# A change to a kernel

A Trainium2 kernel in raw Bass. Each change is traced through the code before it is run; then its result is given, and at the end why.

## The inputs

From the reference program:

~~~python
D_MODEL = 1024
BATCH = 1
SEQ = 256
DEPTH = 2
N_EVEN = (DEPTH + 1) // 2
N_ODD = DEPTH // 2
D_FF = 2816
RMS_EPS = 1e-6
ROPE_THETA = 10000.0
GLA_HEADS = 4
GLA_DK = 64
GLA_DV = 128
GLA_GATE_RANK = 16
GLA_GATE_TAU = 16.0
GLA_CHUNK = 64
POOL_WINDOWS = (2, 4, 8, 16)
POOL_GROUPS = 4
POOL_GROUP_DIM = 128
POOL_DIM = POOL_GROUPS * POOL_GROUP_DIM
ATT_HEADS = 8
ATT_KV_HEADS = 2
ATT_HEAD_DIM = 128
IDX_HEADS = 4
IDX_DIM = 64
TOPK_MAX = 256
Q_BLOCK = 128
EVEN_SIZES = (GLA_HEADS * GLA_DK, GLA_HEADS * GLA_DK, GLA_HEADS * GLA_DV, GLA_HEADS * GLA_DV, GLA_GATE_RANK, POOL_DIM)
EVEN_IN = sum(EVEN_SIZES)
EVEN_SPLITS = tuple(int(s) for s in np.cumsum(EVEN_SIZES)[:-1])
EVEN_MIX = GLA_HEADS * GLA_DV + POOL_DIM
ODD_SIZES = (ATT_HEADS * ATT_HEAD_DIM, ATT_KV_HEADS * ATT_HEAD_DIM, ATT_KV_HEADS * ATT_HEAD_DIM, IDX_HEADS * IDX_DIM, IDX_DIM, IDX_HEADS)
ODD_IN = sum(ODD_SIZES)
ODD_SPLITS = tuple(int(s) for s in np.cumsum(ODD_SIZES)[:-1])
DEPTH_2 = 1
def setup_inputs(seed=0):
    out = dict(first_inputs(seed))
    for name, value in second_inputs(seed + 1).items():
        if name != "x":
            out[name + "_2"] = value
    return out
def setup_inputs(seed=0):
    import zlib
    import numpy as np
    out = dict(_drawn_inputs(seed))
    spreads = {}
    factors = {'ffn2_norm': 3.265,
     'gla_out_norm': 3.535,
     'pool_scale': 2.679,
     'ffn1_norm_2': 6.562,
     'mix_norm_2': 8.0,
     'mla_q_lat_norm_2': 8.0,
     'mla_kv_lat_norm_2': 8.0,
     'mla_q_nope_gain_2': 8.0,
     'mla_q_rope_gain_2': 8.0,
     'mla_k_nope_gain_2': 8.0,
     'mla_k_rope_gain_2': 8.0,
     'fox_q_gain_2': 8.0,
     'fox_k_gain_2': 8.0,
     'b_gate_2': 37.188,
     'ffn2_norm_2': 7.416}
    for name, (base, spread) in spreads.items():
        noise = np.random.default_rng([zlib.crc32(name.encode()), seed]).standard_normal(out[name].shape)
        drawn = base * np.exp(spread * noise) if base else spread * noise
        out[name] = __import__('jax').numpy.asarray(drawn.astype(out[name].dtype))
    for name, factor in factors.items():
        out[name] = (out[name] * factor).astype(out[name].dtype)
    return out
~~~

## The kernel

This version passes the check below. Parts that the changes do not touch are left out, as marked.

~~~python
from contextlib import ExitStack
import numpy as np
import concourse.bass as bass
from concourse import mybir
ALU = mybir.AluOpType
ACT = mybir.ActivationFunctionType
AX = mybir.AxisListType.X
F32 = mybir.dt.float32
F32R = mybir.dt.float32r
I32 = mybir.dt.int32
D = 1024
FF = 2816
# ... lines 13 to 19 left out
def constants():
    t = np.arange(128)
    ident = np.eye(128, dtype=np.float32)
    masks = [np.tile(np.eye(128, dtype=np.int32), (1, 2))]
    for s in LEVELS:
        i = t[(t // s) % 2 == 1]
        m = (t[:, None] // (2 * s) == i[None, :] // (2 * s)) & ((t[:, None] // s) % 2 == 0)
        masks.append(np.tile(m.astype(np.int32), (1, 2)))
    masks = np.ascontiguousarray(np.concatenate(masks, axis=1))
# ... lines 29 to 49 left out
    return {"c_ident": ident, "c_masks": masks, "c_win0": win0, "c_win1": win1,
# ... lines 51 to 53 left out
        self.sem, self.step, self.count, self.at, self.known = sem, step, 0, {}, False
    def mark(self, *names):
        self.count += self.step
        for n in names:
            assert self.at.get(n) == (self.count if self.known else None), n
            self.at[n] = self.count
        return self.sem
# ... lines 61 to 69 left out
    def wait_ge(self, sem, value):
        if self.seen.get(sem.name, 0) < value:
            self.seen[sem.name] = value
            self.e.wait_ge(sem, value)
class Counting:
    def op(self, *args, **kwargs):
        return self
    matmul = transpose = copy = mul = activation = tensor_tensor = tensor_scalar = tensor_copy = op
# ... lines 78 to 85 left out
        self.act, self.key, self.k_off, self.at = act, key, k_off, {}
# ... lines 87 to 90 left out
class Ffn:
    def __init__(self, name, x, gate, g0, up, u0, down, XT):
        self.name, self.x = name, x
        chunks = [(c, min(512, FF - c)) for c in range(0, FF, 512)]
        self.g = [Job(f"{name}g{i}", gate, full_blocks(D), [(g0 + c, n)], XT, ("xt", x)) for i, (c, n) in enumerate(chunks)]
        self.u = [Job(f"{name}u{i}", up, full_blocks(D), [(u0 + c, n)], XT, ("xt", x)) for i, (c, n) in enumerate(chunks)]
        self.d = [Job(f"{name}d{i}", down, full_blocks(FF), [(512 * i, 512)], None, (name, "ht")) for i in range(2)]
    def order(self):
        g, u = self.g, self.u
        o = [(g[0], 0), (u[0], 0), (g[0], 1), (u[0], 1)]
        for c in range(1, 6):
            o += [(g[c], 0), (g[c], 1), (u[c], 0), (u[c], 1)]
        return o + [(d, i) for d in self.d for i in range(6)]
# ... lines 104 to 111 left out
def both(job):
    return [(job, i) for i in range(len(job.blocks))]
def bc(ap, dim, n):
    a = ap.unsqueeze(dim)
    shape = list(a.shape)
    shape[dim] = n
    return a.broadcast_to(shape)
def program(nc, T, out):
    with ExitStack() as ctx:
# ... lines 121 to 124 left out
        ps = ctx.enter_context(nc.psum_tensor("ps", [128, 8, 512], F32))
# ... lines 126 to 137 left out
        s_turn = signal("s_turn")
        s_act = signal("s_act")
        s_dve = signal("s_dve")
# ... lines 141 to 146 left out
        X = sb("X", [128, 2, D])
        XT = Turned(sb("xt_hi", [128, 8, 256], F32R), sb("xt_lo", [128, 8, 256], F32R))
# ... lines 149 to 158 left out
        RS = sb("RS", [128, 2])
# ... lines 160 to 163 left out
        def col_jobs(name, w, K, ranges, act, key):
            return [Job(f"{name}{i}", w, full_blocks(K), [r] if isinstance(r, tuple) else r, act, key)
                    for i, r in enumerate(ranges)]
        wi1, wo1, wi2, wo2 = (T[n] for n in ("ffn1_wi", "ffn1_wo", "ffn2_wi", "ffn2_wo"))
        a1 = Ffn("a1", "in", wi1[0], 0, wi1[0], FF, wo1[0], XT)
        a2 = Ffn("a2", "gla", wi2[0], 0, wi2[0], FF, wo2[0], XT)
        b1 = Ffn("b1", "a2", wi1[1], 0, wi1[1], FF, wo1[1], XT)
# ... lines 171 to 178 stand in the diff
        di, dk, dq0, dq1, dv = col_jobs("dsa", T["odd_w_in"][0], D,
                                        [(1536, 324), (1024, 256), (0, 512), (512, 512), (1280, 256)], XT, ("xt", "b1"))
        d_out = col_jobs("dsa_out", T["odd_w_out"][0], D, [(0, 512), (512, 512)], YT, ("yt", "dsa"))
        lat, fq, fk, fv, *gate2 = col_jobs("mla", T["w_in_2"][0], D, [[(0, 352), (1888, 8)], (352, 512), (864, 512), (1376, 512)]
                                           + [(1896 + 512 * i, 512) for i in range(4)], XT, ("xt", "c1"))
        qb = [Job(f"qb{i}", T["mla_w_qb_2"][0], [(0, 2, (128, 64))], [c], YT, ("yt", "lat")) for i, c in enumerate([(0, 512), (512, 256)])]
        kvb = [Job(f"kvb{i}", T["mla_w_kvb_2"][0], [(0, 1, 128)], [(512 * i, 512)], YT, ("yt", "lat"), 2) for i in range(2)]
        bm = col_jobs("bm", T["w_branch_mla_2"][0], 512, [(0, 512), (512, 512)], YT, ("yt", "mla"))
        bf = col_jobs("bf", T["w_branch_fox_2"][0], 512, [(0, 512), (512, 512)], YT, ("yt", "fox"))
        for j in bf:
            j.k_off = 4
# ... lines 190 to 196 stand in the diff
                + together(lat, fq) + both(fk) + [(fv, 0), (qb[0], 0), (fv, 1), (qb[1], 0)]
                + [(gate2[0], 0), (kvb[0], 0), (gate2[0], 1), (kvb[1], 0)] + both(gate2[1]) + both(gate2[2]) + both(gate2[3])
                + [(bf[0], 0), (bf[1], 0), (bm[0], 0), (bm[1], 0)] + together(*c_out) + c2.order())
        for v, (job, i) in enumerate(plan):
            job.at[i] = v
        def pieces(v):
            job, i = plan[v]
# ... lines 204 to 208 left out
        class Pair:
            def __init__(self, name):
                i = pair_of[name]
                self.ap = ps[:, 2 * i:2 * i + 2, :]
                self.flat = self.ap.rearrange("p b n -> p (b n)")
        gcols, at = {}, 0
# ... lines 215 to 232 left out
        for name, src, n in gain_rows:
# ... lines 234 to 252 left out
        gains_of = {"in": lambda kt: G0[:, kt:kt + 1], "a1": lambda kt: gain("mx", kt), "gla": lambda kt: gain("f2", kt),
# ... lines 254 to 272 left out
        with ExitStack() as sc:
            a1.room(lambda *a: sb(*a, c=sc))
        early.close()
        with ExitStack() as sc:
            masks = sb("g_masks", [128, 1152], I32, sc)
# ... lines 278 to 282 left out
            AL = sb("g_al", [128, 2, 16], F32, sc)
            ALT = sb("g_alt", [16, 256], F32, sc)
            QK = sb("g_qk", [128, 2, 512], F32, sc)
# ... lines 286 to 288 left out
            gQT = sb("g_qt", [128, 2, 256], F32, sc)
            gKT = sb("g_kt", [128, 2, 256], F32, sc)
# ... lines 291 to 295 left out
            Kx = sb("g_kx", [128, 2, 2, 256], F32, sc)
            Qx = sb("g_qx", [128, 2, 2, 128], F32, sc)
            ST = sb("g_st", [128, 4, 2, 128], F32, sc)
            STX = sb("g_stx", [128, 4, 128], F32, sc)
# ... lines 300 to 327 left out
        final_gain = sb("final_gain", [128, D], F32, fin)
# ... lines 329 to 333 left out
        with ExitStack() as sc:
# ... lines 335 to 338 left out
            FQ = sb("m_fq", [128, 2, 512], F32, sc)
            FK = sb("m_fk", [128, 2, 512], F32, sc)
# ... lines 341 to 357 left out
        def rope_parts(x, heads, f0, step, f, spare, tt):
            cos, sin, nsin = (bc(trig[:, tt, i, f0:f0 + step * (f - 1) + 1:step], 1, heads) for i in range(3))
# ... lines 360 to 368 left out
        before_rs = {"in": None, "a1": "in", "gla": "a1", "a2": "gla", "b1": "a2", "dsa": "b1", "b2": "dsa",
                     "fin": "b2", "c1": "fin", "mla": "c1"}
        def sync(e):
            q = Waits(e)
            def load(v):
                job, i = plan[v]
# ... lines 375 to 378 left out
                if isinstance(nr, tuple):
                    (c0, wd), = job.cols
                    for j, n in enumerate(nr):
                        e.dma_start(raw[0:n, v % RAW, j * wd:(j + 1) * wd], job.w[k0 + 128 * j:k0 + 128 * j + n, c0:c0 + wd]).then_inc(
# ... lines 383 to 386 left out
                for c0, n in job.cols:
                    src = job.w[k0:k0 + nk * nr, c0:c0 + n].rearrange("(k p) n -> p k n", p=nr)
                    e.dma_start(slot[:, :, at:at + n], src).then_inc(s.mark((v, c0), *([v] if at + n == job.width else [])), 16)
                    at += n
            def load_first():
                job, _ = plan[0]
                c0, n = job.cols[0]
                for j in range(4):
                    e.dma_start(raw[:, 0, j * n:(j + 1) * n], job.w[128 * j:128 * j + 128, c0:c0 + n]).then_inc(s_first[j].mark(0), 16)
# ... lines 396 to 407 left out
            for name, src, n in gain_rows:
                g = gcols[name]
                e.dma_start(rows[g:g + n, 0:src.shape[1]], src).then_inc(s_rows.mark(name), 16)
            for c in (64, 72):
                e.dma_start(rows[n_rows - 1:n_rows, c:c + 8], T["fox_b_f_2"]).then_inc(s_rows.mark(*(["all"] if c == 72 else [])), 16)
            for v in range(3, len(plan)):
# ... lines 414 to 420 left out
        def tensor(e):
            q = Waits(e)
            idle = [(0, ()), (1, ()), (2, ()), (3, ())]
            def take(name):
                i, emptied = idle.pop(0)
                for mark in emptied:
                    q.wait_ge(*mark)
                pair_of[name] = i
                return Pair(name)
            def give(name, *emptied):
                idle.append((pair_of[name], emptied))
            def steps(job, i, j0=0, j1=4):
                v = job.at[i]
                k0, nk, _ = job.blocks[i]
                pair = take(job.name) if i == 0 and j0 == 0 else Pair(job.name)
                wd, end = job.width, i == len(job.blocks) - 1
                order = [(j, tt) for j in range(j0, min(j1, nk)) for tt in range(2)]
                if v == len(plan) - 1:
                    order = [(j, tt) for tt in range(2) for j in range(nk)]
                for j, tt in order:
                    kt, n = k0 // 128 + j + job.k_off, job.rows(i, j)
                    q.wait_ge(*s_dve[job.key, kt])
                    q.wait_ge(*s_lo[v, j])
                    hi_w, lo_w = (w[0:n, v % SPLIT, j * wd:(j + 1) * wd] for w in (whi, wlo))
                    h, l = (a[0:n, kt, 128 * tt:128 * tt + 128] for a in (job.act.hi, job.act.lo))
                    o = pair.ap[:, tt, 0:wd]
                    e.matmul(o, h, hi_w, start=i == 0 and j == 0, stop=False)
                    e.matmul(o, h, lo_w, start=False, stop=False)
                    t = e.matmul(o, l, hi_w, start=False, stop=end and j == nk - 1)
                    if j == nk - 1:
                        t.then_inc(s_mm.mark((v, tt), *([(job.name, tt)] if end else [])), 1)
            def turn(name, sources, key, kt0):
                pair = take(name)
# ... lines 454 to 459 left out
            def turn_x(x, n):
                q.wait_ge(*(s_x[n]["x"] if x == "in" else s_dve["x", x, n, 1]))
                turn(("xt", x, n), [[X[:, tt, (4 * n + b) * 128:(4 * n + b + 1) * 128] for tt in range(2)] for b in range(4)], ("xt", x), 4 * n)
            def ffn(f):
                name, g, u, d = f.name, f.g, f.u, f.d
                def flip(c):
                    pair = take(("h", name, c))
# ... lines 467 to 482 left out
                for c in range(1, 6):
# ... lines 484 to 486 left out
                    if f is a1 and c == 3:
# ... lines 488 to 490 left out
                    if f is a1 and c == 2:
# ... lines 492 to 511 left out
            def gain_turn():
                pair = take("gains")
# ... lines 514 to 516 left out
            def position_turn():
                pair = take("pos")
# ... lines 519 to 521 left out
            def scores(at, g, queries, keys, scale_rows):
                name = at.name
                p1, p0 = take((name, "s", g, 1)), take((name, "s", g, 0))
# ... lines 525 to 534 left out
            def probabilities(at, g, i):
                name = at.name
                a, b = take((name, "p", g, 0)), take((name, "p", g, 1))
# ... lines 538 to 548 left out
            def values(at, g, v, width, key, kt0):
                name = at.name
                pair = take((name, "v", g))
# ... lines 552 to 560 left out
                give((name, "v", g), s_dve[key, kt0 + 4 // per - 1])
            def gla():
                def decays():
                    pair = take("alt")
                    q.wait_ge(*s_act["al"])
                    for tt in range(2):
# ... lines 567 to 572 stand in the diff
                    for hp in range(2):
                        t = e.matmul(pair.ap[:, hp, 0:256], gw[:, 128 * hp:128 * hp + 128], ALT[:, :], start=True, stop=True)
                    t.then_inc(s_turn.mark("z"), 1)
# ... lines 576 to 582 stand in the diff
                                            QK[:, tt, 128 * c:128 * c + 128], ident[:, :])
                    t.then_inc(s_turn.mark("qkt"), 1)
                    give("qkt", s_act["gqt"], s_dve["gkt"])
                def diagonal():
                    pair = take(("lv", 0))
                    q.wait_ge(*s_act["gqt"])
                    q.wait_ge(*s_dve["gkt"])
                    for r in range(2):
                        for hp in range(2):
                            for tt in range(2):
                                p, tk = slice(64 * r, 64 * r + 64), slice(128 * tt, 128 * tt + 128)
                                c0 = 512 * r + 256 * hp + 128 * tt
                                t = e.matmul(pair.flat[:, c0:c0 + 128], gKT[p, hp, tk], gQT[p, hp, tk], start=True, stop=True)
                    t.then_inc(s_turn.mark(("lv", 0)), 1)
# ... lines 597 to 608 stand in the diff
                            for tt in range(2):
# ... lines 610 to 616 stand in the diff
                    for g in range(4):
                        o = pair.flat[:, 256 * g:256 * g + 256]
                        e.matmul(o, U[:, 0, 128 * g:128 * g + 128], win0[:, g, :], start=True, stop=False)
                        t = e.matmul(o[:, 128:256], U[:, 1, 128 * g:128 * g + 128], win1[:, g, :], start=False, stop=True)
                    t.then_inc(s_turn.mark("pools"), 1)
                    give("pools", s_act["pt"])
                def pool_mix():
                    pair = take("mixp")
                    q.wait_ge(*s_act["pt"])
                    for g in range(4):
                        t = e.matmul(pair.flat[:, 256 * g:256 * g + 256], pw[:, g, :], PT[:, g, :], start=True, stop=True)
                    t.then_inc(s_turn.mark("mixp"), 1)
# ... lines 629 to 642 stand in the diff
                diagonal()
                steps(gv, 0, 1)
                level(1)
                level(2)
                pools()
                steps(gv, 1)
                level(3)
                level(4)
                pool_mix()
                give(gv.name, s_act["gv"])
# ... lines 653 to 662 stand in the diff
                for tt in range(2):
                    for h in range(4):
                        hh = (h % 2) * 2 + h // 2
                        c = slice(128 * h, 128 * h + 128)
                        o = pair.ap[:, tt, c]
                        t = e.matmul(o, ST[:, hh, tt, :], V[:, tt, c], start=True, stop=tt == 0)
                        if tt == 1:
                            t = e.matmul(o, STX[:, hh, :], V[:, 0, c], start=False, stop=True)
                    t.then_inc(s_turn.mark(("go", tt)), 1)
                give("go", s_dve["O"])
                steps(g_out[0], 0)
                steps(g_out[1], 0, 0, 2)
                q.wait_ge(*s_dve["O"])
                turn("got", [[O[:, tt, 128 * h:128 * h + 128] for tt in range(2)] for h in range(4)], ("yt", "gla"), 0)
                steps(g_out[1], 0, 2)
                steps(g_out[0], 1)
                give(g_out[0].name, s_dve["x", "gla", 0, 1])
                steps(g_out[1], 1, 0, 3)
                turn_x("gla", 0)
                steps(g_out[1], 1, 3)
                give(g_out[1].name, s_dve["x", "gla", 1, 1])
            def dsa():
                def index_turn():
                    a, b = take("iq"), take("ik")
# ... lines 687 to 697 left out
                def index_scores():
                    p1, p0 = take(("is", 1)), take(("is", 0))
# ... lines 700 to 708 left out
                def key_turn():
                    pair = take("dkt")
# ... lines 711 to 717 left out
                def query_turn(n):
                    pair = take(("dqt", n))
# ... lines 720 to 722 left out
                    for h in range(4):
                        for tt in range(2):
                            c0 = 512 * n + 128 * h
                            t = e.transpose(pair.flat[:, 256 * h + 128 * tt:256 * h + 128 * tt + 128], dQ[:, tt, c0:c0 + 128], ident[:, :])
# ... lines 727 to 778 left out
            def mla():
                def lat_turn():
                    q.wait_ge(*s_act["lat"])
                    turn("latt", [[LAT[:, tt, c:c + n] for tt in range(2)] for c, n in ((0, 128), (128, 64), (192, 128))], ("yt", "lat"), 0)
                    pair = take("ft")
# ... lines 784 to 788 left out
                def head_turn(name, buf, at_, n, g):
                    pair = take(name)
                    for h in range(4):
                        for tt in range(2):
                            c0 = at_(4 * g + h)
                            t = e.transpose(pair.flat[0:n, 256 * h + 128 * tt:256 * h + 128 * tt + 128], buf[:, tt, c0:c0 + n], ident[:, :])
# ... lines 795 to 810 left out
                def rope_key_turn():
                    pair = take("krt")
# ... lines 813 to 912 left out
            def mixed_turn(n):
                q.wait_ge(*s_dve["mixed", n])
                src = (FQ, FK)[n]
                turn(("mixt", n), [[src[:, tt, 128 * b:128 * b + 128] for tt in range(2)] for b in range(4)], ("xt", "mixed"), 4 * n)
            q.wait_ge(*s_const["all"])
            pair = take("g0")
# ... lines 919 to 921 left out
            ffn(a1)
            gla()
# ... lines 924 to 930 left out
        def scalar(e):
            q = Waits(e)
            at_unit = [0]
            def unit():
                v = at_unit[0]
                at_unit[0] += 1
                if v < len(plan):
                    for js, n, c in pieces(v):
                        high(v, js, n, c)
# ... lines 940 to 944 left out
            def turned(name, act, kt0, gains, rows=(128,) * 4):
                pair = Pair(name)
                q.wait_ge(*s_turn[name])
                for b in range(0, len(rows), 2):
                    for i in range(b, min(b + 2, len(rows))):
                        n = rows[i]
                        t = e.mul(act.hi[0:n, kt0 + i, :], pair.flat[0:n, 256 * i:256 * i + 256], 1.0 if gains is None else gains(i)[0:n, :])
                    t.then_inc(s_act.mark((name, "hi", b)), 1)
            def turn_x(x, n):
                q.wait_ge(*s_dve["g0" if x == "in" else "gains"])
                turned(("xt", x, n), XT, 4 * n, lambda i: gains_of[x](4 * n + i))
# ... lines 956 to 963 left out
            def scaled(name, dst, job, rs, lo=0, hi=None):
                q.wait_ge(*s_mm[job.name, 1])
                pair = Pair(job.name)
                for tt in range(2):
                    t = e.mul(dst(tt), pair.ap[:, tt, lo:hi or job.width], rs[:, tt:tt + 1])
                t.then_inc(s_act.mark(name), 1)
            def ffn(f):
                name, g, u = f.name, f.g, f.u
                def silus(c):
                    s, w = c % 2, g[c].width
                    pair = Pair(g[c].name)
# ... lines 975 to 978 left out
                    for tt in range(2):
                        e.activation(f.SG[:, s, tt, 0:w], pair.ap[:, tt, 0:w], ACT.Silu,
                                     scale=RS[:, tt:tt + 1]).then_inc(s_act.mark(("silu", name, c, tt)), 1)
                def flip(c):
                    nq = g[c].width // 128
                    pair = Pair(("h", name, c))
# ... lines 985 to 991 left out
                if f is a1:
# ... lines 993 to 1000 left out
                for c in range(1, 6):
# ... lines 1002 to 1004 left out
                    if f is a1 and c == 3:
# ... lines 1006 to 1037 left out
            def probabilities(at, g, before=None):
# ... lines 1039 to 1042 left out
                e.copy(at.P0[:, :, :], Pair((name, "p", g, 0)).flat.rearrange("p (h t) -> p h t", h=4)).then_inc(s_act.mark((name, "P0", g)), 1)
            def gla():
                def level_weights(lv):
                    s, w = (LEVELS + [128])[lv - 1], lv % 2
                    dv = Df[:, w, :, :].rearrange("p h (n w) -> p (h n) w", w=2 * s)
                    ev = Ex[:, w, :, :].rearrange("p h (n w) -> p (h n) w", w=2 * s)
                    q.wait_ge(*s_dve["df", lv])
                    if lv > 2:
                        q.wait_ge(*s_pool["qx", lv - 2])
                    e.activation(ev[:, :, 0:s], dv[:, :, 0:s], ACT.Exp, scale=-1.0).then_inc(s_act.mark(("ex", lv, 0)), 1)
                    e.activation(ev[:, :, s:2 * s], dv[:, :, s:2 * s], ACT.Exp).then_inc(s_act.mark(("ex", lv, 1)), 1)
                unit()
                turn_x("a1", 1)
                unit()
# ... lines 1057 to 1071 stand in the diff
                scaled("gu", lambda tt: U[:, tt, :], gu, RS)
                unit()
                level_weights(3)
                level_weights(4)
                q.wait_ge(*s_turn["pools"])
                e.copy(PT[:, :, :], Pair("pools").flat.rearrange("p (g t) -> p g t", g=4)).then_inc(s_act.mark("pt"), 1)
# ... lines 1078 to 1081 left out
                scaled("gv", lambda tt: V[:, tt, :], gv, RS)
# ... lines 1083 to 1086 left out
                scaled("gg", lambda tt: GA[:, tt, :], gg, RS)
                q.wait_ge(*s_act["gg"])
# ... lines 1089 to 1091 left out
                pair = Pair("go")
                for i in range(8):
# ... lines 1094 to 1096 left out
                    q.wait_ge(*s_act["gsq", i - 4] if i >= 4 else s_act["sq", "a1", 1, 1])
# ... lines 1098 to 1102 left out
                squares("gla", 0)
                unit()
                turn_x("gla", 0)
                squares("gla", 1)
            def dsa():
                def query_turn(n):
                    q.wait_ge(*s_turn["dqt", n])
                    e.copy(dQT[:, 4 * n:4 * n + 4, :], Pair(("dqt", n)).flat.rearrange("p (h t) -> p h t", h=4)).then_inc(s_act.mark(("dqt", n)), 1)
# ... lines 1111 to 1115 left out
                scaled("di", lambda tt: Iq[:, tt, :], di, RS)
                unit()
                scaled("dk", lambda tt: dK[:, tt, :], dk, RS)
                unit()
                q.wait_ge(*s_turn["iq"])
                e.copy(QIT[:, :, :], Pair("iq").flat[0:64, :].rearrange("p (h t) -> p h t", h=4)).then_inc(s_act.mark("qit"), 1)
                q.wait_ge(*s_turn["ik"])
                e.copy(KIT[:, :], Pair("ik").flat[0:64, 0:256]).then_inc(s_act.mark("kit"), 1)
                for tt, dst in ((1, R1), (0, R0)):
                    w = 128 * (tt + 1)
                    q.wait_ge(*s_turn["is", tt])
                    e.activation(dst[:, :, :], Pair(("is", tt)).flat[:, 0:4 * w].rearrange("p (h s) -> p h s", h=4),
# ... lines 1128 to 1130 left out
                e.copy(dKT[:, :, :], Pair("dkt").flat[:, 0:512].rearrange("p (g t) -> p g t", g=2)).then_inc(s_act.mark("dkt"), 1)
                scaled(("dq", 0), lambda tt: dQ[:, tt, 0:512], dq0, RS)
                unit()
                unit()
                scaled(("dq", 1), lambda tt: dQ[:, tt, 512:1024], dq1, RS)
# ... lines 1136 to 1139 left out
                scaled("dv", lambda tt: dV[:, tt, :], dv, RS)
# ... lines 1141 to 1153 left out
            def mla():
# ... lines 1155 to 1164 left out
                def fox_turn(g):
                    for name, dst, scale in (("fxq", mQT, 0.125), ("fxk", mKT, gain("fxg", 0, 64))):
                        q.wait_ge(*s_turn[name, g])
                        e.mul(dst[0:64, 4 * g:4 * g + 4, :], Pair((name, g)).flat[0:64, :].rearrange("p (h t) -> p h t", h=4),
                              scale).then_inc(s_act.mark((name, g)), 1)
                def mla_turn(g):
                    q.wait_ge(*s_turn["m_", "s", ("f", 1), 0])
                    q.wait_ge(*s_turn["mq", g])
                    e.copy(mQT[:, 4 * g:4 * g + 4, :], Pair(("mq", g)).flat[0:96, :].rearrange("p (h t) -> p h t", h=4)).then_inc(s_act.mark(("mq", g)), 1)
                    q.wait_ge(*s_turn["mk", g])
                    e.mul(mKT[0:64, 4 * g:4 * g + 4, :], Pair(("mk", g)).flat[0:64, :].rearrange("p (h t) -> p h t", h=4),
# ... lines 1176 to 1182 left out
                scaled("lat", lambda tt: LAT[:, tt, :], lat, RS)
                scaled("fq", lambda tt: FQ[:, tt, :], fq, RS)
                q.wait_ge(*s_act["lat"])
                for tt in range(2):
                    for i, (c0, n) in enumerate(((0, 192), (192, 128), (320, 32))):
                        q.wait_ge(*s_act.now())
                        e.activation(junk[:, 0:n], LAT[:, tt, c0:c0 + n], ACT.Square,
# ... lines 1190 to 1194 left out
                scaled("fk", lambda tt: FK[:, tt, :], fk, RS)
# ... lines 1196 to 1203 left out
                scaled(("qf", 0), lambda tt: QF[:, tt, 0:512], qb[0], r_lat)
                unit()
                scaled("fv", lambda tt: FV[:, tt, :], fv, RS)
                unit()
                fox_turn(0)
                scaled(("qf", 1), lambda tt: QF[:, tt, 512:768], qb[1], r_lat)
# ... lines 1210 to 1214 left out
                scaled(("kv", 0), lambda tt: KVF[:, tt, 0:512], kvb[0], r_lat[:, 2:4])
# ... lines 1216 to 1219 left out
                scaled(("kv", 1), lambda tt: KVF[:, tt, 512:1024], kvb[1], r_lat[:, 2:4])
# ... lines 1221 to 1229 left out
                e.copy(mKT[64:96, :, :], bc(Pair("krt").ap[64:96, 0, 0:256], 1, 8)).then_inc(s_act.mark("krt"), 1)
# ... lines 1231 to 1250 left out
                turned(("mixt", 0), XT, 0, None)
                unit()
                unit()
                turned(("mixt", 1), XT, 4, None)
# ... lines 1255 to 1260 left out
            pcs = pieces(0)
            high(0, *pcs[0])
            at_unit[0] = 1
            turn_x("in", 0)
            for p in pcs[1:]:
                high(0, *p)
            unit()
            ffn(a1)
            gla()
# ... lines 1270 to 1276 left out
        def vector(e):
# ... lines 1278 to 1282 left out
            def unit():
                v = at_unit[0]
                at_unit[0] += 1
                if v < len(plan):
                    ps_ = pieces(v)
                    for p in ps_:
                        low(v, *p, done=p is ps_[-1])
            def low(v, js, n, c, done):
                q.wait_ge(*s_hi[v, js[0]])
                e.tensor_tensor(wlo[0:n, v % SPLIT, c], raw[0:n, v % RAW, c], whi[0:n, v % SPLIT, c].bitcast(F32),
                                ALU.subtract).then_inc(s_lo.mark(*[(v, j) for j in js], *([(v, "all")] if done else [])), 1)
            def turned(name, key, act, kt0, gains, rows=(128,) * 4):
                pair = Pair(name)
                for b in range(0, len(rows), 2):
                    q.wait_ge(*s_act[name, "hi", b])
                    for i in range(b, min(b + 2, len(rows))):
                        n = rows[i]
                        src, h, l = pair.flat[0:n, 256 * i:256 * i + 256], act.hi[0:n, kt0 + i, :], act.lo[0:n, kt0 + i, :]
                        if gains is None:
                            t = e.tensor_tensor(l, src, h.bitcast(F32), ALU.subtract)
                        else:
                            t = e.scalar_tensor_tensor(l, src, gains(i)[0:n, :], h.bitcast(F32), ALU.mult, ALU.subtract)
                        t.then_inc(s_dve.mark((key, kt0 + i)), 1)
            def turn_x(x, n):
                turned(("xt", x, n), ("xt", x), XT, 4 * n, lambda i: gains_of[x](4 * n + i))
            def rsqrt(src, n, scales, dst, name):
                v, a, b, y = nv[:, 0:n], na[:, 0:n], nb[:, 0:n], ny[:, 0:n]
                q.wait_ge(*norm_done[0])
                for c, m, s in scales:
                    e.tensor_scalar(nv[:, c:c + m], src[:, c:c + m], s, EPS, ALU.mult, ALU.add).then_inc(s_dve.mark(), 1)
# ... lines 1313 to 1326 left out
            def row_scale(x, dst, name):
# ... lines 1328 to 1332 left out
                rsqrt(ssum[:, :], 2, [(0, 2, 1.0 / D)], dst[:, :], name)
            def add_to_x(version, n, job, scale, turned_x, squared):
                pair = Pair(job.name)
                q.wait_ge(*s_turn["xt", turned_x, n])
# ... lines 1337 to 1341 left out
            def ffn(f, rs=None):
                name, g, u, d = f.name, f.g, f.u, f.d
                rs = rs or f.x
                def combine(c):
                    s, w = c % 2, g[c].width
                    pair = Pair(u[c].name)
# ... lines 1348 to 1350 left out
                    for tt in range(2):
                        q.wait_ge(*s_act["silu", name, c, tt])
                        e.scalar_tensor_tensor(f.H[:, s, tt, 0:w], pair.ap[:, tt, 0:w], RS[:, tt:tt + 1], f.SG[:, s, tt, 0:w],
                                               ALU.mult, ALU.mult).then_inc(s_dve.mark(("H", name, c, tt)), 1)
                def flip(c):
                    nq = g[c].width // 128
                    pair = Pair(("h", name, c))
                    for tt in range(2):
                        q.wait_ge(*s_act["hh", name, c, tt])
                        hh, ll = (a[:, 4 * c:4 * c + nq, 128 * tt:128 * tt + 128] for a in (f.hT.hi, f.hT.lo))
                        src = pair.ap[:, tt, 0:128 * nq].rearrange("p (q t) -> p q t", q=nq)
                        names = [((name, "ht"), 4 * c + i) for i in range(nq)] if tt == 1 else []
                        e.tensor_tensor(ll, src, hh.bitcast(F32), ALU.subtract).then_inc(s_dve.mark(*names), 1)
# ... lines 1364 to 1366 left out
                if f is a1:
                    row_scale("in", RS, ("rs", "in"))
# ... lines 1369 to 1375 left out
                for c in range(1, 6):
# ... lines 1377 to 1379 left out
                    if f is a1 and c == 3:
# ... lines 1381 to 1383 left out
                    if f is a1 and c == 2:
# ... lines 1385 to 1397 left out
                if f is not c2 and f is not b2:
                    row_scale(name, RS, ("rs", name))
            def second_scale():
                row_scale("b2", RF, "rf")
                q.wait_ge(*s_mix["fin"])
                for m in range(2):
                    q.wait_ge(*s_turn["xt", "b2", m])
# ... lines 1405 to 1409 left out
            def third_scale():
                row_scale("fin", RS, "rs_fin")
                after_mine()
                e.tensor_tensor(RS[:, :], RS[:, :], RF[:, :], ALU.mult).then_inc(s_dve.mark(("rs", "b2")), 1)
            def all_gains():
                q.wait_ge(*s_turn["gains"])
                e.tensor_copy(G[:, 0:n_rows], Pair("gains").ap[:, 0, 0:n_rows]).then_inc(s_dve.mark(), 1)
# ... lines 1417 to 1420 left out
            def rotation_tables():
# ... lines 1422 to 1424 left out
                e.tensor_copy(pos[:, :], Pair("pos").flat[:, 0:4]).then_inc(s_dve.mark("pos"), 1)
# ... lines 1426 to 1456 left out
            def rotate(x, heads, f0, step, f, spare, tt, name):
# ... lines 1458 to 1460 left out
                for dst, src, table in parts:
                    e.tensor_tensor(dst, src, table, ALU.mult).then_inc(s_dve.mark(), 1)
                after_mine()
                e.tensor_tensor(x, a, b, ALU.add).then_inc(s_dve.mark(name), 1)
            def logits(at, g, i, scale, over, before=None):
                name = at.name
                for tt in (1, 0):
# ... lines 1468 to 1472 left out
                    src = Pair((name, "s", g, tt)).flat[:, 0:4 * w].rearrange("p (h s) -> p h s", h=4)
                    e.scalar_tensor_tensor(L, src, scale, bc(over[:, tt, 0:w], 1, 4), ALU.mult, ALU.add).then_inc(s_dve.mark((name, "L", g, tt)), 1)
# ... lines 1475 to 1487 left out
            def probabilities(at, g, before=None):
# ... lines 1489 to 1492 left out
                e.tensor_copy(at.P1[:, :, :], Pair((name, "p", g, 1)).flat[:, 0:512].rearrange("p (h t) -> p h t", h=4)).then_inc(s_dve.mark((name, "P1", g)), 1)
            def gla():
                def level_in(lv):
                    s, w = (LEVELS + [128])[lv - 1], lv % 2
                    n = 256 // s
                    bv = B[:, :, :].rearrange("p h (n w) -> p (h n) w", w=2 * s)
                    dv_ = Df[:, w, :, :].rearrange("p h (n w) -> p (h n) w", w=2 * s)
                    if lv > 2:
                        q.wait_ge(*s_act["ex", lv - 2, 1])
# ... lines 1502 to 1513 stand in the diff
                        e.copy_predicated(ST[:, :, :, :].rearrange("p h a i -> p h (a i)"), m, src).then_inc(s_dve.mark(("picked", 0)), 1)
                        return
# ... lines 1516 to 1522 stand in the diff
                    e.copy_predicated(o, mm, sr).then_inc(s_dve.mark(("picked", lv)), 1)
                unit()
                turn_x("a1", 1)
                unit()
                unit()
                unit()
# ... lines 1529 to 1534 stand in the diff
                                    ALU.add).then_inc(s_dve.mark(*(["z"] if hp else [])), 1)
                log_sigmoid(Z[:, :, :], E[:, :, :], 1.0 / 16.0, "z")
                q.wait_ge(*s_pool["ones"])
# ... lines 1538 to 1545 stand in the diff
                unit()
                place(0)
                place(1)
                level_in(3)
                place(2)
                level_in(4)
                unit()
                place(3)
                level_in(5)
                place(4)
                level_in(6)
                turned("mixp", ("yt", "gla"), YT, 4, lambda i: gain("psc", i))
                unit()
                place(5)
# ... lines 1560 to 1568 stand in the diff
                for tt in range(2):
                    for h in range(4):
                        c = slice(128 * h, 128 * h + 128)
                        e.scalar_tensor_tensor(O[:, tt, c], Pair("go").ap[:, tt, c], r8[:, 4 * tt + h:4 * tt + h + 1], GA[:, tt, c],
                                               ALU.mult, ALU.mult).then_inc(s_dve.mark(*(["O"] if (tt, h) == (1, 3) else [])), 1)
                unit()
                unit()
                turned("got", ("yt", "gla"), YT, 0, lambda i: gain("gon", i))
                unit()
                add_to_x("gla", 0, g_out[0], 1.0, "a1", "a1")
                unit()
                turn_x("gla", 0)
                add_to_x("gla", 1, g_out[1], 1.0, "a1", "a1")
                row_scale("gla", RS, ("rs", "gla"))
            def dsa():
# ... lines 1584 to 1652 left out
                row_scale("dsa", RS, ("rs", "dsa"))
            def mla():
                def head_norm(name, on_pool):
                    views = norm_views[name]
                    for i, x in enumerate(views):
                        n = x.shape[2]
                        src = norm_room[i % 2][:, 0:8 * n].rearrange("p (h n) -> p h n", h=8)
                        q.wait_ge(*s_act["hnsq", name, i])
                        q.wait_ge(*norm_done[0])
                        e.tensor_reduce(s24[:, 8 * i:8 * i + 8], src, AX, ALU.add).then_inc(s_dve.mark(("hns", name, i)), 1)
# ... lines 1663 to 1672 left out
                def gate(i):
                    pair = Pair(gate2[i].name)
                    q.wait_ge(*s_mm[gate2[i].name, 1])
                    q.wait_ge(*s_gate["all"])
                    for tt in range(2):
                        x = SG[:, tt, 512 * i:512 * i + 512]
                        e.scalar_tensor_tensor(x, pair.ap[:, tt, :], RS[:, tt:tt + 1], x, ALU.mult, ALU.add).then_inc(
# ... lines 1680 to 1704 left out
                e.tensor_scalar(C[64:80, 0, :], Pair("ft").ap[64:80, 1, 0:256], G[64:80, gcols["bff"]:gcols["bff"] + 1], None,
# ... lines 1706 to 1750 left out
                for n in range(2):
# ... lines 1752 to 1756 left out
                    for tt in range(2):
                        e.tensor_tensor(mixed[n][:, tt, :], Pair(bf[n].name).ap[:, tt, :], SG[:, tt, 1024 + 512 * n:1536 + 512 * n],
                                        ALU.mult).then_inc(s_dve.mark(*([("mixf", n)] if tt else [])), 1)
                for n in range(2):
                    unit()
                    if n:
                        turned(("mixt", 0), ("xt", "mixed"), XT, 0, None)
                    q.wait_ge(*s_mm[bm[n].name, 1])
                    q.wait_ge(*s_act["sig", 0])
                    for tt in range(2):
                        gs = SG[:, tt, 512 * n:512 * n + 512]
                        e.tensor_tensor(gs, Pair(bm[n].name).ap[:, tt, :], gs, ALU.mult).then_inc(s_dve.mark(*([("gated", n)] if tt else [])), 1)
# ... lines 1769 to 1772 left out
                turned(("mixt", 1), ("xt", "mixed"), XT, 4, None)
                unit()
                add_to_x("mla", 0, c_out[0], 1.0, "c1", "c1")
                unit()
                turn_x("mla", 0)
                add_to_x("mla", 1, c_out[1], 1.0, "c1", "c1")
# ... lines 1779 to 1787 stand in the diff
                low(0, *p, done=p is pcs[-1])
            at_unit[0] = 1
            unit()
            ffn(a1)
            gla()
# ... lines 1793 to 1799 left out
        def gpsimd(e):
# ... lines 1801 to 1803 left out
            def rotate(x, heads, f0, step, f, spare, tt, name):
# ... lines 1805 to 1808 left out
                for dst, src, table in parts:
                    e.tensor_tensor(dst, src, table, ALU.mult).then_inc(s_pool.mark(), 1)
# ... lines 1811 to 1816 left out
            def gla():
                phase_done(a1)
                e.dma_start(masks[:, :], T["c_masks"]).then_inc(s_mix.mark(), 16)
# ... lines 1820 to 1822 left out
                e.dma_start(gw[:, :], T["gla_gate_w"][0]).then_inc(s_mix.mark("gla"), 16)
                e.memset(ST[:, :, :, :], 0.0).then_inc(s_pool.mark("st"), 1)
                e.memset(Kx[:, :, :, :], 0.0).then_inc(s_pool.mark("kx0"), 1)
                e.memset(ones[:, :], 1.0).then_inc(s_pool.mark("ones"), 1)
                for lv in range(1, 9):
                    s, w = (LEVELS + [128])[lv - 1], lv % 2
                    ev = Ex[:, w, :, :].rearrange("p h (n w) -> p (h n) w", w=2 * s)
                    kv = Kx[:, w, :, :].rearrange("p h (n w) -> p (h n) w", w=2 * s)
                    kt = gKT[:, :, :].rearrange("p h (n w) -> p (h n) w", w=2 * s)
                    qt = gQT[:, :, :].rearrange("p h (n w) -> p (h n) w", w=2 * s)
                    qx = Qx[:, w, :, :].rearrange("p h (n w) -> p (h n) w", w=s)
                    q.wait_ge(*s_act["ex", lv, 0])
                    q.wait_ge(*s_dve["gkt"])
                    if lv > 2:
                        q.wait_ge(*s_turn["lv", lv - 2])
                    else:
                        q.wait_ge(*s_pool["kx0"])
                    e.tensor_tensor(kv[:, :, 0:s], kt[:, :, 0:s], ev[:, :, 0:s], ALU.mult).then_inc(s_pool.mark(("kx", lv)), 1)
                    q.wait_ge(*s_act["ex", lv, 1])
                    e.tensor_tensor(qx, qt[:, :, s:2 * s], ev[:, :, s:2 * s], ALU.mult).then_inc(s_pool.mark(("qx", lv)), 1)
# ... lines 1843 to 1851 left out
            def mla():
# ... lines 1853 to 1883 left out
                for tt, x in enumerate(head_views(QF, 96, 64, 96)):
                    after_mine()
                    e.tensor_tensor(x, x, bc(rope_gain[:, 0, :], 1, 8), ALU.mult).then_inc(s_pool.mark(), 1)
# ... lines 1887 to 1893 left out
            gla()
# ... lines 1895 to 1920 left out
_INS = ["x", "positions", "ffn1_norm", "ffn1_wi", "ffn1_wo", "mix_norm", "ffn2_norm", "ffn2_wi", "ffn2_wo", "even_w_in",
# ... lines 1922 to 1931 left out
    arrays, T = {}, {}
# ... lines 1933 to 1942 left out
~~~

## The check

Each version is built for the chip and then run in the instruction-level simulator with its race detector on. The run must end, and the outputs must be finite and agree with the reference within bounds. A version can fail by a data race, a semaphore race, a deadlock, NaN or inf, wrong values, a read of memory that it has not written, or a refusal by the build. The simulator fills memory that was never written with NaN and refuses most reads of bytes that still belong to an earlier tile.

## Change 1, to the kernel above

~~~diff
--- before.py
+++ after.py
@@ -171,8 +171,8 @@
         b2 = Ffn("b2", "dsa", wi2[1], 0, wi2[1], FF, wo2[1], XT)
         c1 = Ffn("c1", "b2", T["ffn1_w_gate_2"][0], 0, T["ffn1_w_up_2"][0], 0, T["ffn1_w_down_2"][0], XT)
         c2 = Ffn("c2", "mla", T["ffn2_w_gate_2"][0], 0, T["ffn2_w_up_2"][0], 0, T["ffn2_w_down_2"][0], XT)
-        ga, gqk, gu, gv, gg = col_jobs("gla", T["even_w_in"][0], D,
-                                       [(1536, 16), (0, 512), (1552, 512), (512, 512), (1024, 512)], XT, ("xt", "a1"))
+        ga, gk, gu, gv, gg = col_jobs("gla", T["even_w_in"][0], D,
+                                      [[(1536, 16), (0, 256)], (256, 256), (1552, 512), (512, 512), (1024, 512)], XT, ("xt", "a1"))
         g_out = col_jobs("gla_out", T["even_w_out"][0], D, [(0, 512), (512, 512)], YT, ("yt", "gla"))
         for j in g_out:
             j.blocks = [(512, 4, 128), (0, 4, 128)]
@@ -190,7 +190,7 @@
         c_out = col_jobs("c_out", T["w_o_2"][0], D, [(0, 512), (512, 512)], XT, ("xt", "mixed"))
         def together(a, b):
             return [(a, 0), (b, 0), (a, 1), (b, 1)]
-        plan = (a1.order() + together(ga, gqk) + both(gu) + both(gv) + both(gg) + together(*g_out)
+        plan = (a1.order() + together(ga, gk) + both(gu) + both(gv) + both(gg) + together(*g_out)
                 + a2.order() + b1.order()
                 + together(di, dk) + both(dq0) + both(dq1) + both(dv) + together(*d_out)
                 + b2.order() + c1.order()
@@ -567,6 +567,7 @@
                         t = e.transpose(pair.flat[0:16, 128 * tt:128 * tt + 128], AL[:, tt, :], ident[:, :])
                     t.then_inc(s_turn.mark("alt"), 1)
                     give("alt", s_dve["alt"])
+                    flips()
                     pair = take("z")
                     q.wait_ge(*s_dve["alt"])
                     q.wait_ge(*s_mix["gla"])
@@ -576,7 +577,7 @@
                     give("z", s_dve["z"])
                 def flips():
                     pair = take("qkt")
-                    q.wait_ge(*s_act["qk"])
+                    q.wait_ge(*s_act["gk"])
                     for c in range(4):
                         for tt in range(2):
                             t = e.transpose(pair.flat[:, 256 * c + 128 * tt:256 * c + 128 * tt + 128],
@@ -597,12 +598,13 @@
                     give(("lv", 0), s_dve["picked", 0])
                 def level(lv):
                     w = lv % 2
-                    pair = take(("lv", lv))
+                    name = ("lvs", (lv + 1) // 2)
+                    pair = take(name) if w else Pair(name)
                     q.wait_ge(*s_pool["qx", lv])
                     for r in range(2):
                         for hp in range(2):
                             p = slice(64 * r, 64 * r + 64)
-                            c0 = 512 * r + 256 * hp
+                            c0 = 512 * r + 256 * hp + 128 * (1 - w)
                             if lv == 8:
                                 t = e.matmul(pair.flat[:, c0:c0 + 128], Kx[p, w, hp, 0:128], Qx[p, w, hp, :], start=True, stop=True)
                                 continue
@@ -610,7 +612,8 @@
                                 t = e.matmul(pair.flat[:, c0 + 64 * tt:c0 + 64 * tt + 64], Kx[p, w, hp, 128 * tt:128 * tt + 128],
                                              Qx[p, w, hp, 64 * tt:64 * tt + 64], start=True, stop=True)
                     t.then_inc(s_turn.mark(("lv", lv)), 1)
-                    give(("lv", lv), s_dve["picked", lv])
+                    if w == 0:
+                        give(name, s_dve["picked", lv])
                 def pools():
                     pair = take("pools")
                     q.wait_ge(*s_act["gu"])
@@ -629,14 +632,13 @@
                     give("mixp", s_dve[("yt", "gla"), 7])
                 steps(ga, 0)
                 turn_x("a1", 1)
-                steps(gqk, 0)
+                steps(gk, 0)
                 steps(ga, 1)
-                steps(gqk, 1)
-                give(ga.name, s_act["al"])
-                give(gqk.name, s_act["qk"])
+                steps(gk, 1)
+                give(ga.name, s_act["gq"])
+                give(gk.name, s_act["gk"])
                 steps(gu, 0)
                 decays()
-                flips()
                 steps(gu, 1)
                 give(gu.name, s_act["gu"])
                 steps(gv, 0, 0, 1)
@@ -653,10 +655,11 @@
                 steps(gg, 0)
                 level(5)
                 level(6)
-                steps(gg, 1)
-                give(gg.name, s_act["gg"])
+                steps(gg, 1, 0, 3)
                 level(7)
                 level(8)
+                steps(gg, 1, 3)
+                give(gg.name, s_act["gg"])
                 pair = take("go")
                 q.wait_ge(*s_act["gv"])
                 q.wait_ge(*s_dve["picked", 8])
@@ -1057,15 +1060,16 @@
                 unit()
                 unit()
                 q.wait_ge(*s_dve["rs", "a1"])
-                scaled("al", lambda tt: AL[:, tt, :], ga, RS)
-                scaled("qk", lambda tt: QK[:, tt, :], gqk, RS)
-                unit()
+                scaled("al", lambda tt: AL[:, tt, :], ga, RS, 0, 16)
+                scaled("gq", lambda tt: QK[:, tt, 0:256], ga, RS, 16)
+                scaled("gk", lambda tt: QK[:, tt, 256:512], gk, RS)
+                unit()
+                q.wait_ge(*s_turn["qkt"])
+                e.mul(gQT[:, :, :], Pair("qkt").flat[:, 0:512].rearrange("p (h t) -> p h t", h=2), 0.125).then_inc(s_act.mark("gqt"), 1)
                 q.wait_ge(*s_dve["zabs"])
                 e.activation(E[:, :, :], E[:, :, :], ACT.Exp, scale=-1.0).then_inc(s_act.mark("zexp"), 1)
                 q.wait_ge(*s_act["zexp"])
                 e.activation(E[:, :, :], E[:, :, :], ACT.Ln, bias=1.0).then_inc(s_act.mark("zln"), 1)
-                q.wait_ge(*s_turn["qkt"])
-                e.mul(gQT[:, :, :], Pair("qkt").flat[:, 0:512].rearrange("p (h t) -> p h t", h=2), 0.125).then_inc(s_act.mark("gqt"), 1)
                 level_weights(1)
                 level_weights(2)
                 unit()
@@ -1502,12 +1506,16 @@
                     q.wait_ge(*s_dve["b"])
                     e.tensor_tensor(dv_, bv, bv[:, :, s - 1:s].broadcast_to([128, n, 2 * s]), ALU.subtract).then_inc(s_dve.mark(("df", lv)), 1)
                 def place(lv):
-                    src = Pair(("lv", lv)).flat.rearrange("p (h n) -> p h n", h=4)
-                    q.wait_ge(*s_turn["lv", lv])
+                    if lv == 0:
+                        src = Pair(("lv", 0)).flat.rearrange("p (h n) -> p h n", h=4)
+                    else:
+                        half = 128 * (1 - lv % 2)
+                        src = Pair(("lvs", (lv + 1) // 2)).flat.rearrange("p (h n) -> p h n", h=4)[:, :, half:half + 128]
+                    q.wait_ge(*s_turn["lv", lv + lv % 2])
                     if lv == 8:
-                        e.tensor_copy(STX[:, :, :], src[:, :, 0:128]).then_inc(s_dve.mark(("picked", 8)), 1)
+                        e.tensor_copy(STX[:, :, :], src).then_inc(s_dve.mark(("picked", 8)), 1)
                         return
-                    m = bc(masks[:, 256 * lv if lv == 0 else 256 + 128 * (lv - 1):256 + 128 * lv], 1, 4)
+                    m = bc(masks[:, 0:256] if lv == 0 else masks[:, 128 + 128 * lv:256 + 128 * lv], 1, 4)
                     if lv == 0:
                         q.wait_ge(*s_mix["gla"])
                         q.wait_ge(*s_pool["st"])
@@ -1516,7 +1524,7 @@
                     s = LEVELS[lv - 1]
                     o = ST[:, :, :, :].rearrange("p h a (n b c) -> p h (a n) b c", b=2, c=s)[:, :, :, 1, :]
                     mm = m.rearrange("p h (n c) -> p h n c", c=s)
-                    sr = src[:, :, 0:128].rearrange("p h (n c) -> p h n c", c=s)
+                    sr = src.rearrange("p h (n c) -> p h n c", c=s)
                     if s == 1:
                         o, mm, sr = o[:, :, :, 0], mm[:, :, :, 0], sr[:, :, :, 0]
                     q.wait_ge(*s_dve["picked", lv - 1])
@@ -1529,6 +1537,8 @@
                 unit()
                 q.wait_ge(*s_turn["alt"])
                 e.tensor_copy(ALT[:, :], Pair("alt").flat[0:16, 0:256]).then_inc(s_dve.mark("alt"), 1)
+                q.wait_ge(*s_turn["qkt"])
+                e.tensor_copy(gKT[:, :, :], Pair("qkt").flat[:, 512:1024].rearrange("p (h t) -> p h t", h=2)).then_inc(s_dve.mark("gkt"), 1)
                 q.wait_ge(*s_turn["z"])
                 for hp in range(2):
                     e.tensor_scalar(Z[:, hp, :], Pair("z").ap[:, hp, 0:256], gain("gb", hp), None,
@@ -1538,8 +1548,6 @@
                 after_mine()
                 for hp in range(2):
                     e.tensor_tensor_scan(B[:, hp, :], ones[:, :], Z[:, hp, :], 0.0, ALU.mult, ALU.add).then_inc(s_dve.mark(*(["b"] if hp else [])), 1)
-                q.wait_ge(*s_turn["qkt"])
-                e.tensor_copy(gKT[:, :, :], Pair("qkt").flat[:, 512:1024].rearrange("p (h t) -> p h t", h=2)).then_inc(s_dve.mark("gkt"), 1)
                 level_in(1)
                 level_in(2)
                 unit()
@@ -1560,9 +1568,9 @@
                 level_in(7)
                 place(6)
                 level_in(8)
-                unit()
                 place(7)
                 place(8)
+                unit()
                 q.wait_ge(*s_act["gsq", 7])
                 rsqrt(s8[:, :], 8, [(0, 8, 1.0 / 128)], r8[:, :], "r8")
                 after_mine()
@@ -1779,9 +1787,9 @@
                 row_scale("mla", RS, ("rs", "mla"))
             e.memset(rows[:, :], 0.0).then_inc(s_dve.mark("rows"), 1)
             pcs = pieces(0)
-            low(0, *pcs[0], done=False)
             q.wait_ge(*s_turn["g0"])
             e.tensor_copy(G0[:, :], Pair("g0").ap[:, 0, 0:8]).then_inc(s_dve.mark("g0"), 1)
+            low(0, *pcs[0], done=False)
             after_mine()
             turn_x("in", 0)
             for p in pcs[1:]:
~~~

### Trace

1. The hunks in order.
- Jobs: `ga` becomes `[(1536, 16), (0, 256)]`, width 272; `gqk` (512) becomes `gk` on `(256, 256)`.
- Plan: `together(ga, gk)`, still four units.
- `decays`: `flips()` is called between "alt" and "z"; `flips` waits on `s_act["gk"]`.
- `level`/`give`: levels 1-2, 3-4, 5-6 and 7-8 share one PSUM pair under `("lvs", k)`, in column halves 0 and 128.
- Tensor order: gives renamed; `flips()` dropped from after `decays()`; the last j of `gg` block 1 moves behind `level(8)`.
- Scalar: "al" from columns 0:16, "gq" from 16, "gk"; the gQT multiply moves before the exp.
- Vector: `place` reads halves and waits for the even level; the gKT copy moves up; one `unit()` moves behind `place(8)`; `low(0, ...)` moves behind the G0 copy.

2. Weight columns. EVEN_SIZES are 256, 256, 512, 512, 16, 512, so q is 0-255, k 256-511 and the gate 1536-1551. `ga` holds the gate in 0:16 and q in 16:272. `scaled("gq", ..., ga, RS, 16)` has `hi or job.width` = 272, giving 256 columns for `QK[:, tt, 0:256]`. `gk` fills 256:512. All 512 columns of QK have a writer. Four j slices of 272 make 1088 columns, fewer than the 2048 of a 512-wide job. The list form goes through `[r] if isinstance(r, tuple) else r`, as `lat` does. The load loop marks (v,1536), then (v,0) and v when 16+256 = 272. The names are distinct.

3. Does `flips` see all of QK? "al", "gq" and "gk" are marked in that order on `s_act`, all by ScalarE, which the Trainium skill's PSUM page calls a strict FIFO queue. Waiting for "gk" covers "gq". `give(ga.name, s_act["gq"])` covers both reads of `ga`. Closed.

4. PSUM pairs. Name the four pairs p0-p3 with `ga`=p0, the turn p1 and `gk`=p2; the idle list is then p3, p1, p0, p2. This start order is illustrative, because the end of `ffn` is left out. `gu` takes p3, alt p1, qkt p0 (after "gq"), z p2 (after "gk"), `gv` p1 (after "alt"), level 0 p0 (after gqt/gkt), lvs 1 p2 (after "z"), pools p3 (after "gu"). Then lvs 2 takes p0 (picked 0), mixp p2 (picked 2), `gg` p3 ("pt"), lvs 3 p0 (picked 4), lvs 4 p2 (yt 7), go p1 ("gv"). At most three are held together. Each take waits on a mark whose producer needs no later tensor work: picked 2 comes from `place(2)`, which needs no level after level 2. No cycle here.

5. New order around alt, qkt and z. Tensor: `gu` block 0, alt transposes after "al", qkt transposes after "gk", z after "alt". Scalar: al, gq, gk, `unit()`, wait qkt, gQT, wait zabs. Vector: five units, ALT, wait qkt, gKT, wait z. Tensor needs only al/gk for qkt, and those precede the scalar wait. VectorE reads flat 512:1024 (the pair's second bank), ScalarE 0:512 (the first), after all transposes are marked. No shared bank. The pair is given with both gqt and gkt. The gKT copy used to stand between the scan and `level_in(1)`; does that leave a read-after-write on B? `level_in` has `q.wait_ge(*s_dve["b"])`. Closed.

6. Shared halves. `level(1)`: w=1, c0 = 512r+256hp; `level(2)`: c0+128. `place(1)` takes `half` = 128*(1-1) = 0, `place(2)` 128, `place(8)` 128, matching w=0. Head index 2r+hp agrees with `h=4` blocks of 256. Could VectorE read half 0 while TensorE writes half 128 of the same bank, a collision? `q.wait_ge(*s_turn["lv", lv + lv % 2])` makes places 1, 3, 5, 7 wait for levels 2, 4, 6, 8. No overlap. The give comes only at the even level, with its "picked", after the odd one on VectorE.

7. `start=True` of level 2 clears the bank's written bits over level 1's half. The Trainium skill's PSUM page says bits, not data, are cleared; nothing accumulates there, so the data stays. Row tiles: r=0 writes bank 0, r=1 bank 1, so different row tiles never share a bank, and level 1's r=1 against level 2's r=0 is also two banks.

8. Do the waits for the even level form a cycle? `place(1)` needs df 2: `level_in(2)` precedes it. `place(3)` follows `level_in(4)`; `place(5)` follows `level_in(6)`; `place(7)` follows `level_in(8)`. `level_in(lv)` needs ex lv-2, and Kx/Qx reuse needs turn lv-2, earlier in every queue. No "picked" feeds these except through the pairs of step 4. Closed on these lines.

9. Masks: `128 + 128*lv` equals 256+128(lv-1); level 0 keeps 0:256. `src.rearrange("p h (n c) ...")` splits a unit-step run of 128, legal. `STX` receives [128,4,128].

10. `gg` split. `steps(gg, 1, 0, 3)` then `steps(gg, 1, 3)` cover j 0-2 and 3; i=1, so no new take; the mm mark falls at j=3. But the moved vector `unit()` sits behind `place(8)`: could it be the unit that makes `gg` block 1's low part? The plan has 36 units for `a1`, then ga0=36, gk0=37, ga1=38, gk1=39, gu 40-41, gv 42-43, gg 44-45, out 46-49. `gla` on VectorE has 14 calls, the moved one being the tenth. Units 0 and 1 are made before `ffn(a1)`. If `ffn` makes 36 calls, the tenth is 47, and 45 is the eighth, after `level_in(4)`. With no lead the tenth would be 45 and the engine would hang. The guard `if v < len(plan)` in `unit` fits calls running ahead of the plan, which favours a lead of two; the `ffn` unit lines are left out.

11. Scalar counterpart: its unit 47 may wait for `gg` block 1's matmuls, now after `level(8)`, which need `level_weights(8)`. Scalar lines 1078-1081 and 1083-1086, with those calls, are left out. A unit ahead of `level_weights(8)` with a split depth of two would hang; one after it would not. The printed lines do not settle it. On VectorE the moved unit is behind `place(8)`, consistent with that dependency.

12. First lines: `low(0, pcs[0])` after the G0 copy marks `s_lo`, not `s_dve`, so `after_mine()` still waits for "g0" before `turn_x` uses G0 as scalar. Tensor's g0 turn is issued before any `steps`. Closed.

13. Weighing. Values, banks, names and marks agree throughout. The riskiest new access is `place` reading an odd half in a bank that the even level writes, closed by `s_turn["lv", lv + lv % 2]`. What stays open is a hang from unit placement in the left-out lines. The forecast is a pass.

Verdict before the run: it passes the check (chance of passing: 82 in 100).

### Result

The version passed the check. It also gave the right result on a Trainium2 chip.

## Why change 1 passed

A near version failed with a data race:

~~~text
PsumBankConflict: PSUM bank conflict (core 0): PE WRITE(ps) and the earlier PE WRITE(ps) both use PSUM bank 4, partitions 0-31, and nothing orders them: the earlier instruction is PE instruction #1111 and engine PE is only synchronized with PE instructions through #1051. PSUM collision: two Tensor Engine matmuls from different row tiles (stationary operands at SBUF partitions 0 and 64, tiling mode 64x128) write the same PSUM bank quadrant (partitions 0-127 and 0-127) without ordering. The PE array runs different row tiles of one tiling mode concurrently; on trn2 this is NRT error 1004 (PSUM_COLLISION) at 4 or more fp32 columns per matmul and silently wrong sums at 1-2 columns.
[cut]
~~~

From that version to this one:

~~~diff
--- before.py
+++ after.py
@@ -601,15 +601,14 @@
                     name = ("lvs", (lv + 1) // 2)
                     pair = take(name) if w else Pair(name)
-                    bank = pair.ap[:, 1 - w, :]
                     q.wait_ge(*s_pool["qx", lv])
                     for r in range(2):
                         for hp in range(2):
                             p = slice(64 * r, 64 * r + 64)
-                            c0 = 256 * r + 128 * hp
+                            c0 = 512 * r + 256 * hp + 128 * (1 - w)
                             if lv == 8:
-                                t = e.matmul(bank[:, c0:c0 + 128], Kx[p, w, hp, 0:128], Qx[p, w, hp, :], start=True, stop=True)
+                                t = e.matmul(pair.flat[:, c0:c0 + 128], Kx[p, w, hp, 0:128], Qx[p, w, hp, :], start=True, stop=True)
                                 continue
                             for tt in range(2):
-                                t = e.matmul(bank[:, c0 + 64 * tt:c0 + 64 * tt + 64], Kx[p, w, hp, 128 * tt:128 * tt + 128],
+                                t = e.matmul(pair.flat[:, c0 + 64 * tt:c0 + 64 * tt + 64], Kx[p, w, hp, 128 * tt:128 * tt + 128],
                                              Qx[p, w, hp, 64 * tt:64 * tt + 64], start=True, stop=True)
                     t.then_inc(s_turn.mark(("lv", lv)), 1)
@@ -1511,6 +1510,7 @@
                         src = Pair(("lv", 0)).flat.rearrange("p (h n) -> p h n", h=4)
                     else:
-                        src = Pair(("lvs", (lv + 1) // 2)).ap[:, 1 - lv % 2, :].rearrange("p (h n) -> p h n", h=4)
-                    q.wait_ge(*s_turn["lv", lv])
+                        half = 128 * (1 - lv % 2)
+                        src = Pair(("lvs", (lv + 1) // 2)).flat.rearrange("p (h n) -> p h n", h=4)[:, :, half:half + 128]
+                    q.wait_ge(*s_turn["lv", lv + lv % 2])
                     if lv == 8:
                         e.tensor_copy(STX[:, :, :], src).then_inc(s_dve.mark(("picked", 8)), 1)
~~~

The easiest place to break is the shared level pair. `level` loops over `r` with `p = slice(64 * r, 64 * r + 64)`, so its matmuls sit in two row tiles, with stationary operands at partitions 0 and 64.

`c0 = 512 * r + 256 * hp + 128 * (1 - w)` keeps r=0 in the pair's first bank and r=1 in its second, for odd and even levels alike. The level only chooses the 128-column half.

The near version instead used `bank = pair.ap[:, 1 - w, :]` with `c0 = 256 * r + 128 * hp`, which put both row tiles of a level into one bank. Its message reports two PE writes to bank 4, with stationary operands at partitions 0 and 64. They are likely the r=0 and r=1 matmuls of one odd level, since bank 4 is the first bank of its pair and `1 - w` is 0 there.

The rule is in the message and in the Trainium skill's PSUM page: different row tiles may not write one bank × quadrant at the same time. The near version on a chip: not run.

With halves, a bank now holds two levels. `q.wait_ge(*s_turn["lv", lv + lv % 2])` therefore makes `place` read an odd level only after the even one has been written. The outcome without that wait: not run.

The trace in hindsight. The forecast was right. Step 7 decided it: "r=0 writes bank 0, r=1 bank 1" is exactly what the near version lacked, and step 6 closed the read side with the even-level wait. 

Recounted: 36 units for `a1`, `gg` block 1 at 45, and 14 `unit` calls in VectorE's `gla` with the moved one tenth; all agree.

Steps 10 and 11 rested on left-out unit lines and left a hang open. The pass settles that the placement does not hang. It does not show the exact lead. Step 4's pair numbers were a stated illustration, because the end of `ffn` is not printed.

To carry over. When matmul outputs of several levels are packed into shared PSUM banks, check that different row tiles still write different banks or are ordered, and that a reader of one half is ordered with the writer of the other half in that bank.
